# A change to a kernel

A Trainium2 kernel in Tile. Each change is traced through the code before it is run; then its result is given, and at the end why.

## The inputs

From the reference program:

~~~python
D_MODEL = 2048
BATCH = 1
SEQ = 512
DEPTH = 1
GRID_W = 64
MIX_DIM = D_MODEL
CONV_DIM = MIX_DIM // 2
NA_HEADS = 16
NA_HEAD_DIM = 64
NA_DIM = NA_HEADS * NA_HEAD_DIM
CONV_K = 31
WIN_H = 8
WIN_W = 16
IN_COLS = 2 * CONV_DIM + 3 * NA_DIM
D_FF = 5632
FFN_K = 3
EPS = 1e-6
kernel_name = "hybrid_conformer_conv_natten_convffn"
_drawn_inputs = setup_inputs
def setup_inputs(seed: int = 0) -> dict:
    key = jax.random.key(seed)
    ks = jax.random.split(key, 18)
    L = DEPTH
    def nrm(k, shape, scale):
        return jax.random.normal(k, shape, jnp.float32) * scale
    return {
        "x": nrm(ks[0], (BATCH, SEQ, D_MODEL), 1.0),
        "attn_norm_g": 1.0 + nrm(ks[1], (L, D_MODEL), 0.02),
        "w_in": nrm(ks[2], (L, D_MODEL, IN_COLS), D_MODEL ** -0.5),
        "conv_dw_w": nrm(ks[3], (L, CONV_K, CONV_DIM), CONV_K ** -0.5),
        "conv_dw_b": nrm(ks[4], (L, CONV_DIM), 0.02),
        "conv_ln_g": 1.0 + nrm(ks[5], (L, CONV_DIM), 0.02),
        "conv_ln_b": nrm(ks[6], (L, CONV_DIM), 0.02),
        "rpb": nrm(ks[7], (L, NA_HEADS, 2 * WIN_H - 1, 2 * WIN_W - 1), 0.1),
        "conv_out_g": 1.0 + nrm(ks[8], (L, CONV_DIM), 0.02),
        "na_out_g": 1.0 + nrm(ks[9], (L, NA_DIM), 0.02),
        "w_out": nrm(ks[10], (L, MIX_DIM, D_MODEL), MIX_DIM ** -0.5),
        "ffn_norm_g": 1.0 + nrm(ks[11], (L, D_MODEL), 0.02),
        "w_up": nrm(ks[12], (L, D_MODEL, 2 * D_FF), D_MODEL ** -0.5),
        "ffn_dw_w": nrm(ks[13], (L, FFN_K, 2 * D_FF), FFN_K ** -0.5),
        "ffn_dw_b": nrm(ks[14], (L, 2 * D_FF), 0.02),
        "w_down": nrm(ks[15], (L, D_FF, D_MODEL), D_FF ** -0.5),
        "final_norm_g": 1.0 + nrm(ks[16], (D_MODEL,), 0.02),
    }
def setup_inputs(seed=0):
    import zlib
    import numpy as np
    out = dict(_drawn_inputs(seed))
    spreads = {}
    factors = {'conv_dw_b': 2.711,
     'conv_ln_g': 4.234,
     'conv_ln_b': 4.912,
     'conv_out_g': 5.575,
     'na_out_g': 5.259,
     'ffn_norm_g': 5.03,
     'ffn_dw_b': 5.051,
     'final_norm_g': 2.902}
    for name, (base, spread) in spreads.items():
        noise = np.random.default_rng([zlib.crc32(name.encode()), seed]).standard_normal(out[name].shape)
        drawn = base * np.exp(spread * noise) if base else spread * noise
        out[name] = __import__('jax').numpy.asarray(drawn.astype(out[name].dtype))
    for name, factor in factors.items():
        out[name] = (out[name] * factor).astype(out[name].dtype)
    return out
~~~

## The kernel

This version passes the check below.

~~~python
from contextlib import ExitStack, contextmanager
import numpy as np
import concourse.bass as bass
import concourse.tile as tile
from concourse import mybir
from concourse.masks import make_identity
from concourse._compat import with_exitstack
F32 = mybir.dt.float32
F32R = mybir.dt.float32r
AF = mybir.ActivationFunctionType
ALU = mybir.AluOpType
AX = mybir.AxisListType
P = 128
D = 2048
S = 512
GW = 64
CONV = 1024
HEADS = 16
DH = 64
NA = 1024
CK = 31
WH = 8
WW = 16
FF = 5632
EPS = 1e-6
KD = D // P
NC_ = CONV // P
NP_ = HEADS // 2
NF = FF // P
U = 8
PAD = CK // 2
KW = 32
BLK = 16
NB = GW // BLK
KC0 = [0, 8, 24, 32]
H = S // 2
CH = 4
NCH = NF // CH
NT = 79
NR = 7
AHEAD = 3
STAT_AT = 1
TICK = 8
IDLE = 9
NW = 4
NEG = -1.0e30
ORDER = "avaaqaaqavqaaqqqqq"
NORM_AT = 3
RA_AFTER = 6
PCOLS = [("g1", KD), ("dww", NC_ * CK), ("dwb", NC_), ("lng", NC_), ("lnb", NC_), ("cog", NC_),
         ("nag", NC_), ("g2", KD), ("fww", 2 * NF * 3), ("fwb", 2 * NF), ("g3", KD)]
POFF = {}
_o = 0
for _n, _w in PCOLS:
    POFF[_n] = _o
    _o += _w
NPAR = _o
@with_exitstack
def layer(ctx: ExitStack, tc: tile.TileContext, xT, w_in, w_v, w_out, w_up, w_down, par, tab, out):
    nc = tc.nc
    consts = ctx.enter_context(tc.tile_pool(name="consts", bufs=1))
    wpool = ctx.enter_context(tc.tile_pool(name="w", bufs=3))
    tp = ctx.enter_context(tc.tile_pool(name="t", bufs=NT))
    sm = ctx.enter_context(tc.tile_pool(name="sm", bufs=2))
    dram = ctx.enter_context(tc.tile_pool(name="dram", bufs=1, space=bass.MemoryType.DRAM))
    psm = ctx.enter_context(tc.tile_pool(name="psm", bufs=3, space=bass.MemoryType.PSUM))
    psa = ctx.enter_context(tc.tile_pool(name="psa", bufs=1, space=bass.MemoryType.PSUM))
    @contextmanager
    def shifted(by):
        at = tc.cur_priority
        tc.cur_priority = max(at + by, 0)
        yield
        tc.cur_priority = at + (tc.cur_priority - max(at + by, 0))
    def t2(name, dt=F32):
        return tp.tile([P, S], dt, tag="t2k", name=name)
    def t4(shape, name):
        return wpool.tile(shape, F32, tag="raw", name=name, bufs=NR)
    pin = tc.keep_in_program_order
    g1 = consts.tile([P, KD], F32, name="g1")
    pin(nc.scalar.dma_start(g1, par[:, POFF["g1"]:POFF["g1"] + KD]))
    prm = consts.tile([P, NPAR], F32, name="prm")
    def pc(name, i):
        o = POFF[name] + i
        return prm[:, o:o + 1]
    ones = consts.tile([P, P], F32, name="ones")
    nc.vector.memset(ones, 1.0)
    ident = consts.tile([P, P], F32, name="ident")
    make_identity(nc, ident)
    def raw_unit(src, n):
        raw = t4([P, U * P], "raw")
        return raw, nc.sync.dma_start(raw[:, :n], src)
    def parts(raw, n):
        hi = wpool.tile([P, U * P], F32R, tag="whi", name="whi", bufs=NW)
        lo = wpool.tile([P, U * P], F32R, tag="wlo", name="wlo", bufs=NW)
        i = nc.scalar.activation(hi[:, :n], raw[:, :n], AF.Copy)
        j = nc.vector.tensor_sub(lo[:, :n], raw[:, :n], hi[:, :n].bitcast(F32))
        return hi, lo, i, j
    def unit(src, n):
        return parts(raw_unit(src, n)[0], n)[:2]
    def mm3(ps, w, wk, mh, ml, start, stop):
        hi, lo = w[:2]
        a = slice(wk * P, (wk + 1) * P)
        nc.tensor.matmul(ps, hi[:, a], mh, start=start, stop=False)
        nc.tensor.matmul(ps, hi[:, a], ml, start=False, stop=False)
        return nc.tensor.matmul(ps, lo[:, a], mh, start=False, stop=stop)
    steps, asteps = [], []
    def tick(behind):
        for todo in (steps, asteps):
            while todo:
                try:
                    with tc.issue_after(behind.ins):
                        next(todo[0])
                    break
                except StopIteration:
                    todo.pop(0)
    plan, made = [], []
    def weights():
        at = weights.at
        weights.at += 1
        while len(made) < min(at + 1 + AHEAD, len(plan)):
            made.append(plan[len(made)]())
        return made[at]
    weights.at = 0
    def split(src, g, name):
        h, l = t2(name + "h", F32R), t2(name + "l", F32R)
        nc.scalar.activation(h, src, AF.Copy, scale=g)
        nc.vector.scalar_tensor_tensor(l, src, g, h.bitcast(F32), op0=ALU.mult, op1=ALU.subtract)
        return h, l
    def sum_sq(acc, src, first, to=slice(0, S)):
        if first:
            nc.scalar.activation(acc, src, AF.Square)
        else:
            q = t2("sq")[:, to]
            nc.scalar.activation(q, src, AF.Square)
            nc.vector.tensor_add(acc, acc, q)
    def rsqrt_steps(accs, n, name, to=slice(0, S), keep=True, col=None):
        if not isinstance(accs, tuple):
            accs = accs,
        m = (to.stop - to.start) // P
        bank = lambda: (psa.tile([P, 2, S], F32, tag="sc", name="st")[:, 0] if col is None else
                        psa.tile([P, S], F32, tag="po", name="st"))
        ps = bank()
        for i in range(m):
            for acc in accs:
                nc.tensor.matmul(ps[:, i:i + 1], acc[:, to.start + i * P:to.start + (i + 1) * P], ones[:, 0:1],
                                 start=acc is accs[0], stop=acc is accs[-1])
        v, r, y = (sm.tile([P, S // P], F32, tag="rs" + c, name="rs" + c)[:, :m] for c in "vry")
        nc.vector.tensor_scalar(v, ps[:, :m], 1.0 / n, EPS, op0=ALU.mult, op1=ALU.add)
        nc.scalar.activation(r, v, AF.Sqrt)
        nc.vector.reciprocal(r, r)
        nc.vector.scalar_tensor_tensor(y, r, -0.5, r, op0=ALU.mult, op1=ALU.mult)
        nc.vector.tensor_mul(y, y, v)
        nc.vector.scalar_tensor_tensor(y, y, 1.5, r, op0=ALU.add, op1=ALU.mult)
        if col is not None:
            nc.vector.tensor_copy(col, y)
        dg = t2("dg")
        for i in range(m):
            nc.vector.tensor_scalar(dg[:, i * P:(i + 1) * P], ident, y[:, i:i + 1], None, op0=ALU.mult)
        yield
        ps = bank()
        nc.tensor.matmul(ps[:, :m * P], ones, dg[:, :m * P], start=True, stop=True)
        if not keep:
            return ps[:, :m * P]
        res = t2(name)
        nc.scalar.activation(res[:, to], ps[:, :m * P], AF.Copy)
        return res
    def rsqrt_value(g):
        while True:
            try:
                next(g)
            except StopIteration as e:
                return e.value
    xs, x1 = [], []
    acc1 = t2("acc1")
    early = [[], []]
    def piece(u, j, c0, c1):
        if c0 == 0:
            early[j].append((t4([P, U * P], "raw"), wpool.tile([P, U * P], F32R, tag="whi", name="whi", bufs=NW),
                             wpool.tile([P, U * P], F32R, tag="wlo", name="wlo", bufs=NW)))
        n = (NC_, 0)[j]
        raw, hi, lo = (t[:, c0 * P:c1 * P] for t in early[j][u])
        pin(nc.sync.dma_start(raw, w_in[n, :, (u * U + c0) * P:(u * U + c1) * P]))
        pin(nc.scalar.activation(hi, raw, AF.Copy))
        pin(nc.vector.tensor_sub(lo, raw, hi.bitcast(F32)))
    idle = consts.tile([P, 1], F32, name="idle")
    pin(nc.scalar.activation(idle, ones[:, 0:1], AF.Square))
    ps = psa.tile([P, S], F32, tag="po", name="idle")
    for _ in range(IDLE):
        pin(nc.tensor.matmul(ps[:, :P], ones, ones, start=True, stop=True))
    pieces = {k: [(u, j, c0, c1) for j in range(2)]
              for k, u, c0, c1 in ((0, 0, 0, 2), (2, 0, 2, 4), (4, 0, 4, 8), (6, 1, 0, 4), (9, 1, 4, 8))}
    for k in range(KD):
        x1.append(t2("x"))
        last = pin(nc.sync.dma_start(x1[k], xT[k]))
        h, l = t2("xh", F32R), t2("xl", F32R)
        pin(nc.scalar.activation(h, x1[k], AF.Copy, scale=g1[:, k:k + 1]))
        pin(nc.vector.scalar_tensor_tensor(l, x1[k], g1[:, k:k + 1], h.bitcast(F32), op0=ALU.mult, op1=ALU.subtract))
        xs.append((h, l))
        for c in pieces.get(k, ()):
            piece(*c)
    with tc.issue_after(last.ins):
        nc.sync.dma_start(prm, par)
    a_, q_ = iter(range(NC_)), iter(range(NP_))
    v_ = iter(range(2))
    for step in ORDER:
        if step == "v":
            i = next(v_)
            for u in range(KD // 2):
                plan.append(lambda i=i, u=u: unit(w_v[i, u], U * P))
            continue
        i = next(a_ if step == "a" else q_)
        for n in ((NC_ + i, i) if step == "a" else (2 * NC_ + j * NP_ + i for j in range(2))):
            for u in range(KD // U):
                plan.append(lambda n=n, u=u: unit(w_in[n, :, u * U * P:(u + 1) * U * P], U * P))
    del plan[:4]
    for half in range(2):
        for d in range(KD):
            plan.append(lambda half=half, d=d: unit(w_out[half, d], U * P))
    rstd, late = [], []
    rcol = consts.tile([P, S // P], F32, name="rcol")
    def stats1():
        for k in range(KD):
            sum_sq(acc1, x1[k], k == 0)
            if k % 4 == 3:
                yield
        for _ in range(STAT_AT):
            yield
        rstd.append((yield from rsqrt_steps(acc1, D, "rstd1", col=rcol)))
    steps.append(stats1())
    def project(n):
        ps = psm.tile([P, S], F32, tag="mm", name="pj")
        for u in range(KD // U):
            w = weights()
            for k in range(U):
                kk = u * U + k
                m = mm3(ps, w, k, xs[kk][0], xs[kk][1], kk == 0, kk == KD - 1)
                if k % TICK == TICK - 1:
                    tick(m)
            while late and rstd:
                late.pop(0)()
        return ps
    vts = []
    def project_values():
        h = len(vts)
        if h == 0:
            both = psa.tile([P, 2, S], F32, tag="sc", name="pv")
            ps = [both[:, 0], both[:, 1]] + [psm.tile([P, S], F32, tag="mm", name="pv") for _ in range(2)]
        else:
            while late:
                late.pop(0)()
            ps = ([psa.tile([P, S], F32, tag="tr", name="pv", bufs=2)] +
                  [psm.tile([P, S], F32, tag="mm", name="pv") for _ in range(3)])
        for u in range(KD // 2):
            w = weights()
            for c in range(2):
                kk = 2 * u + c
                a = slice(c * S, (c + 1) * S)
                for i in range(S // P):
                    xh, xl = (x[:, i * P:(i + 1) * P] for x in xs[kk])
                    nc.tensor.matmul(ps[i], xh, w[0][:, a], start=kk == 0, stop=False)
                    nc.tensor.matmul(ps[i], xh, w[1][:, a], start=False, stop=False)
                    m = nc.tensor.matmul(ps[i], xl, w[0][:, a], start=False, stop=kk == KD - 1)
                if h == 0:
                    tick(m)
            while late and rstd:
                late.pop(0)()
        vd = dram.tile([S, S], F32, name=f"vd{h}")
        for i in range(S // P):
            t = t2("v")
            nc.scalar.activation(t, ps[i], AF.Copy, scale=rcol[:, i:i + 1])
            nc.sync.dma_start(vd[i * P:(i + 1) * P], t)
        by = vd.rearrange("(r c) d -> r c d", c=GW)
        vt = []
        for b in range(NB):
            for ch in range(2):
                vt.append(t2("vt"))
                for r in range(4):
                    nc.sync.dma_start(vt[-1][r * KW:(r + 1) * KW], by[4 * ch + r, KC0[b]:KC0[b] + KW])
        vts.append(vt)
    def project_first():
        while len(made) < AHEAD:
            made.append(plan[len(made)]())
        both = [psa.tile([P, S], F32, tag="tr", name="pj", bufs=2) for _ in range(2)]
        for kk in range(KD):
            for j in range(2):
                m = mm3(both[j], early[j][kk // U][1:], kk % U, xs[kk][0], xs[kk][1], kk == 0, kk == KD - 1)
            if kk % 4 == 3:
                tick(m)
        return both
    ys, ypair = [], []
    def glu(i):
        pg, pv = project_first() if i == 0 else (project(NC_ + i), project(i))
        late.append(lambda: gated(i, pg, pv))
    def gated(i, pg, pv):
        g = t2("gate")
        nc.vector.tensor_mul(g, pg, rstd[0])
        nc.scalar.activation(g, g, AF.Sigmoid)
        nc.vector.tensor_mul(g, g, rstd[0])
        h = t2("ch")
        nc.vector.tensor_mul(h, pv, g)
        with shifted(600):
            if i % 2 == 0:
                ypair.append(t4([P, 2, S], "y"))
            y = ypair[-1][:, i % 2]
            o = POFF["dww"] + i * CK
            nc.vector.tensor_scalar(y, h, prm[:, o + PAD:o + PAD + 1], pc("dwb", i), op0=ALU.mult, op1=ALU.add)
            for j in range(CK):
                if j != PAD:
                    a, b = max(PAD - j, 0), S + min(PAD - j, 0)
                    nc.vector.scalar_tensor_tensor(y[:, a:b], h[:, a + j - PAD:b + j - PAD], prm[:, o + j:o + j + 1],
                                                   y[:, a:b], op0=ALU.mult, op1=ALU.add)
            ys.append(y)
    ma, ra = [], []
    def group_a():
        yield
        yield
        acc = t2("acc")
        nc.vector.tensor_add(acc, ys[0], ys[1])
        for i in range(2, NC_):
            nc.vector.tensor_add(acc, acc, ys[i])
        yield
        ps = psa.tile([P, 2, S], F32, tag="sc", name="st")[:, 0]
        nc.tensor.matmul(ps, ones, acc, start=True, stop=True)
        mu = t2("mu")
        nc.vector.tensor_scalar(mu, ps, 1.0 / CONV, None, op0=ALU.mult)
        acc = t2("acc")
        for i in range(NC_):
            nc.vector.tensor_sub(ys[i], ys[i], mu)
            sum_sq(acc, ys[i], i == 0)
        yield
        yield
        r = yield from rsqrt_steps(acc, CONV, "rln")
        acc = t2("acc")
        for i in range(NC_):
            nc.vector.tensor_mul(ys[i], ys[i], r)
            nc.scalar.activation(ys[i], ys[i], AF.Silu, scale=pc("lng", i), bias=pc("lnb", i))
            ma.append(split(ys[i], pc("cog", i), "ma"))
        for i in range(NC_):
            sum_sq(acc, ys[i], i == 0)
        for _ in range(RA_AFTER):
            yield
        ra.append((yield from rsqrt_steps(acc, CONV, "ra")))
    aos = []
    acc_na = t2("accna")
    def grid(t, c0, w):
        return t.rearrange("p (r c) -> p r c", c=GW)[:, :, c0:c0 + w]
    def qkv(p):
        got = []
        for j, nm in enumerate("qk"):
            ps = project(2 * NC_ + j * NP_ + p)
            if nm == "q":
                t = t2(nm)
                by = "p (r b c) -> p r b c"
                nc.vector.tensor_mul(t.rearrange("p (b r c) -> p r b c", b=NB, r=WH),
                                     ps.rearrange(by, b=NB, r=WH), rstd[0].rearrange(by, b=NB, r=WH))
            else:
                t = t2(nm)
                nc.vector.tensor_mul(t, ps, rstd[0])
            got.append(t)
        return got
    def attend(p, q, k):
        hps = [slice(j * DH, (j + 1) * DH) for j in range(2)]
        vt = vts[p * 2 // NP_]
        cols = [slice(p % (NP_ // 2) * P + j * DH, p % (NP_ // 2) * P + (j + 1) * DH) for j in range(2)]
        po = psa.tile([P, S], F32, tag="po", name="po")
        soft = []
        def scores(b0):
            both = psa.tile([P, 2, 2, 2 * P], F32, tag="sc", name="sc")
            for i in range(2):
                b = b0 + i
                for j, hp in enumerate(hps):
                    m = nc.tensor.matmul(both[:, j, i, :], q[hp, b * P:(b + 1) * P], grid(k, KC0[b], KW)[hp],
                                         start=True, stop=True)
                    if i or j:
                        pin(m)
            for j in range(2):
                tb = t2("tab").rearrange("p (i k) -> p i k", i=2)
                i = nc.sync.dma_start(tb, tab[2 * p + j][:, b0 // 2:b0 // 2 + 2])
                if p == 0:
                    pin(i)
                s = t2("s").rearrange("p (i k) -> p i k", i=2)
                nc.vector.scalar_tensor_tensor(s, both[:, j], DH ** -0.5, tb, op0=ALU.mult, op1=ALU.add)
                nm = sm.tile([P, 2], F32, tag="nm", name="nm")
                nc.vector.tensor_reduce(nm, s, axis=AX.X, op=ALU.max, negate=True)
                su = sm.tile([P, 2], F32, tag="su", name="su")
                for i in range(2):
                    nc.scalar.activation(s[:, i], s[:, i], AF.Exp, bias=nm[:, i:i + 1], accum_out=su[:, i:i + 1])
                nc.vector.reciprocal(su, su)
                for i in range(2):
                    nc.scalar.activation(s[:, i], s[:, i], AF.Copy, scale=su[:, i:i + 1])
                soft.append(s)
        pts = []
        def turn():
            pts.clear()
            for j in range(2):
                s = soft.pop(0)
                ps = psa.tile([P, 4, P], F32, tag="tr", name="trp", bufs=2)
                for i in range(2):
                    for ch in range(2):
                        m = nc.tensor.transpose(ps[:, 2 * i + ch, :], s[:, i, ch * P:(ch + 1) * P], ident)
                        if i or j or ch:
                            pin(m)
                pt = t2("pt").rearrange("p (c k) -> p c k", c=4)
                nc.scalar.activation(pt, ps, AF.Copy)
                pts.append(pt)
        def values(b0):
            for i in range(2):
                b = b0 + i
                for ch in range(2):
                    for j in (1, 0):
                        hp = hps[j]
                        m = nc.tensor.matmul(grid(po, b * BLK, BLK)[hp], vt[2 * b + ch][:, cols[j]],
                                             pts[j][:, 2 * i + ch, :], start=(ch == 0), stop=(ch == 1))
                        if (i, ch, j) != (0, 0, 1):
                            pin(m)
        scores(0)
        yield
        yield
        turn()
        scores(2)
        yield
        values(0)
        yield
        turn()
        yield
        values(2)
        ao = t2("ao")
        nc.scalar.activation(ao, po, AF.Copy)
        aos.append(ao)
        sum_sq(acc_na, ao, p == 0)
    p, n = -1, 0
    for step in ORDER:
        if step == "v":
            project_values()
            continue
        if step == "a":
            if n < 2:
                with tc.issue_after(last.ins):
                    glu(n)
            else:
                glu(n)
            n += 1
            continue
        p += 1
        steps.append(attend(p, *qkv(p)))
        if p == NORM_AT:
            asteps.append(group_a())
    x2 = []
    for d in range(KD):
        xk = t2("x2")
        nc.sync.dma_start(xk, xT[d])
        x2.append(xk)
    def out_half(m, read):
        for d in range(KD):
            w = weights()
            ps = psm.tile([P, S], F32, tag="mm", name="po2")
            for k in range(U):
                i = mm3(ps, w, k, m[k][0], m[k][1], k == 0, k == U - 1)
            tick(i)
            read(d, ps)
    mb, wait = [], []
    def norm_b():
        r = yield from rsqrt_steps(acc_na, NA, "rna")
        for i in range(NP_):
            nc.vector.tensor_mul(aos[i], aos[i], r)
            mb.append(split(aos[i], pc("nag", i), "mb"))
            if i % 2:
                yield
    def read_a(d, ps):
        wait.append((d, ps))
        while ra and wait:
            d, ps = wait.pop(0)
            t = t2("oa")
            nc.vector.tensor_mul(t, ps, ra[0])
            nc.vector.tensor_add(x2[d], x2[d], t)
    steps.append(norm_b())
    assert len(ma) == NC_
    out_half(ma, read_a)
    assert not steps and not asteps and not wait
    sq2 = [dram.tile([P, S], F32, name=f"sq2{i}") for i in range(2)]
    xd = [dram.tile([P, S], F32, name=f"x2d{d}") for d in range(KD)]
    comb = [[] for _ in range(7)]
    def halves(src, c):
        t = t2("xc", F32R)
        nc.scalar.activation(t[:, :H], src, AF.Copy)
        nc.vector.tensor_sub(t[:, H:], src, t[:, :H].bitcast(F32))
        comb[c].append(t)
    def after(d, ps):
        nc.vector.tensor_add(x2[d], x2[d], ps)
        nc.sync.dma_start(xd[d], x2[d])
        q = t2("sq")
        nc.scalar.activation(q, x2[d], AF.Square)
        if d < 2:
            nc.gpsimd.dma_start(sq2[d], q)
        else:
            nc.gpsimd.dma_start(sq2[d % 2], q, accum_op=ALU.add)
        if d % 2 == 0:
            return
        b = []
        for i in (d - 1, d):
            t = t2("b")
            nc.scalar.activation(t, x2[i], AF.Copy, scale=pc("g2", i))
            b += [t[:, :H], t[:, H:]]
        b11, b12, b21, b22 = b
        t = t2("t")
        t1, t2_ = t[:, :H], t[:, H:]
        nc.vector.tensor_sub(t1, b11, b12)
        nc.vector.scalar_tensor_tensor(t2_, b22, -1.0, t1, op0=ALU.mult, op1=ALU.subtract)
        t = t2("t")
        t3, t4_ = t[:, :H], t[:, H:]
        nc.vector.tensor_sub(t3, b22, b12)
        nc.vector.scalar_tensor_tensor(t4_, t2_, -1.0, b21, op0=ALU.mult, op1=ALU.subtract)
        for c, f in enumerate((t4_, t1, t3, b11, t2_, b21, b22)):
            halves(f, c)
    rstd2 = []
    fwn = consts.tile([P, 3 * NF], F32, name="fwn")
    with tc.issue_after(last.ins):
        nc.vector.tensor_scalar(fwn, prm[:, POFF["fww"] + 3 * NF:POFF["fww"] + 6 * NF], -1.0, None, op0=ALU.mult)
    def stats2():
        acc2, q = t2("acc2"), t2("sq")
        nc.sync.dma_start(acc2, sq2[0])
        nc.sync.dma_start(q, sq2[1])
        yield
        nc.vector.tensor_add(acc2, acc2, q)
        rstd2.append((yield from rsqrt_steps(acc2, D, "rstd2")))
    def factors(f):
        def load(q):
            a[q] = raw_unit(w_up[f, q], U * P)[0]
            return a[q]
        def make(c):
            if c == 0:
                return load(A22)
            if c == 1:
                a["s"] = t4([P, U * P], "ws")
                add(a["s"], load(A21), a[A22])
            elif c == 2:
                add(a[A21], a[A21], load(A11))
                return a[A21]
            elif c == 3:
                return a[A11]
            elif c == 4:
                add(a["s"], a["s"], a[A11])
            elif c == 5:
                return load(A12)
            else:
                add(a["s"], a["s"], a[A12])
            return a["s"]
        a = {}
        return [lambda c=c: parts(make(c), U * P)[:2] for c in range(7)]
    A11, A21, A22, A12 = range(4)
    add = nc.vector.tensor_add
    def down_units(c, i, at):
        n = U // CH
        if not c:
            return ()
        if c < NCH - 1:
            return {3: (4 * i,), 6: (4 * i + n,)}.get(at, ())
        return {(1, 3): (0,), (1, 6): (2,), (2, 3): (4,), (2, 6): (6,), (3, 6): range(8, KD, n)}.get((i, at), ())
    def down_weights(f0, d0):
        return w_down[:, (f0 * KD + d0 * CH) * P:(f0 * KD + d0 * CH + U) * P]
    for c in range(NCH):
        for i in range(CH):
            for at, make in enumerate(factors(c * CH + i)):
                plan.append(make)
                for d0 in down_units(c, i, at):
                    plan.append(lambda c=c, d0=d0: unit(down_weights((c - 1) * CH, d0), U * P))
    out_half(mb, after)
    steps.append(stats2())
    def up(f, between):
        def product(c):
            w = weights()
            ps = (psa.tile([P, S], F32, tag="po", name="pu") if c == 6 else
                  psm.tile([P, S], F32, tag="mm", name="pu"))
            for k in range(U):
                hi, lo = (w[i][:, k * P:(k + 1) * P] for i in range(2))
                m = comb[c][k]
                wide = lambda: nc.tensor.matmul(ps, hi, m, start=k == 0, stop=k == U - 1)
                low = lambda: nc.tensor.matmul(ps[:, H:], lo, m[:, :H], start=False, stop=False)
                if k < U - 1:
                    wide()
                    i = low()
                else:
                    low()
                    i = wide()
            tick(i)
            between(c)
            return ps[:, :H], ps[:, H:]
        def copy(to, ps):
            nc.scalar.activation(to, ps, AF.Copy)
        def pair(name):
            return t2(name).rearrange("p (i t) -> p i t", i=2)
        def both(x):
            return x.unsqueeze(1).broadcast_to([P, 2, H])
        vv, low = pair("vv"), pair("pl")
        for i in range(2):
            m, l = product(i)
            copy(vv[:, i], m)
            copy(low[:, i], l)
        m7, l = product(2)
        add(vv, vv, low)
        low = pair("pl")
        copy(low[:, 0], l)
        m1, l = product(3)
        copy(low[:, 1], l)
        uu, v = pair("uu"), pair("vl")
        u, u2 = uu[:, 0], uu[:, 1]
        add(u2, m7, low[:, 0])
        add(v, vv, both(u2))
        m6, l = product(4)
        add(u, m1, low[:, 1])
        low = pair("pl")
        copy(low[:, 0], l)
        add(u2, u, m6)
        m2, l = product(5)
        add(u2, u2, low[:, 0])
        add(v, v, both(u2))
        add(vv[:, 1], vv[:, 1], u2)
        low, g = pair("pl"), pair("g")
        copy(low[:, 0], l)
        add(g[:, 0], u, m2)
        m3, l = product(6)
        copy(low[:, 1], l)
        add(g[:, 1], vv[:, 1], m3)
        add(g, g, low)
        g, v = (t.rearrange("p i t -> p (i t)") for t in (g, v))
        return g, v
    def up_apart(f, between):
        def product(c):
            w = weights()
            ps = (psa.tile([P, S], F32, tag="po", name="pu") if c == 6 else
                  psm.tile([P, S], F32, tag="mm", name="pu"))[:, :H]
            for k in range(U):
                m = comb[c][k]
                i = mm3(ps, w, k, m[:, :H], m[:, H:], k == 0, k == U - 1)
            tick(i)
            between(c)
            return ps
        vv, v, uu, g = (t2(n).rearrange("p (i t) -> p i t", i=2) for n in ("vv", "vl", "uu", "g"))
        both = lambda x: x.unsqueeze(1).broadcast_to([P, 2, H])
        for i in range(2):
            nc.scalar.activation(vv[:, i], product(i), AF.Copy)
        u, u2 = uu[:, 0], uu[:, 1]
        add(v, vv, both(product(2)))
        nc.scalar.activation(u, product(3), AF.Copy)
        add(u2, u, product(4))
        add(v, v, both(u2))
        add(vv[:, 1], vv[:, 1], u2)
        add(g[:, 0], u, product(5))
        add(g[:, 1], vv[:, 1], product(6))
        return tuple(t.rearrange("p i t -> p (i t)") for t in (g, v))
    def conv3(a, n):
        y = t2("uy")
        o = POFF["fww"] + 3 * n
        w, o = (prm, o) if n < NF else (fwn, o - POFF["fww"] - 3 * NF)
        nc.scalar.activation(y, a, AF.Identity, scale=w[:, o + 1:o + 2], bias=pc("fwb", n))
        nc.vector.scalar_tensor_tensor(y[:, 1:], a[:, :S - 1], w[:, o:o + 1], y[:, 1:], op0=ALU.mult, op1=ALU.add)
        nc.vector.scalar_tensor_tensor(y[:, :S - 1], a[:, 1:], w[:, o + 2:o + 3], y[:, :S - 1],
                                       op0=ALU.mult, op1=ALU.add)
        return y
    def hidden(f, between):
        g, v = (up_apart if f < CH else up)(f, between)
        nc.vector.tensor_mul(g, g, rstd2[0])
        nc.vector.tensor_mul(v, v, rstd2[0])
        g, v = conv3(g, f), conv3(v, NF + f)
        nc.scalar.activation(g, g, AF.Silu)
        nc.vector.tensor_mul(g, g, v)
        return g
    def in_two(g):
        h, l = t2("hh", F32R), t2("hl", F32R)
        nc.scalar.activation(h, g, AF.Copy)
        nc.vector.tensor_sub(l, g, h.bitcast(F32))
        return h, l
    def down(hs, ds, wide=False):
        for d0 in ds:
            w = weights()
            for d in range(d0, d0 + U // CH):
                ps = (psm.tile([P, S], F32, tag="mm", name="pd") if wide and d % 5 > 1 else
                      psa.tile([P, S], F32, tag="tr", name="pd", bufs=2))
                for k in range(CH):
                    mm3(ps, w, (d - d0) * CH + k, *hs[k], k == 0, k == CH - 1)
                t = t2("pdc")
                nc.scalar.activation(t, ps, AF.Copy)
                nc.gpsimd.dma_start(xd[d], t, accum_op=ALU.add)
    pend = None
    for c in range(NCH):
        hs = []
        for i in range(CH):
            last = c == NCH - 1 and i == CH - 1
            hs.append(hidden(c * CH + i, lambda at: None if last else down(pend, down_units(c, i, at))))
        hs = [in_two(h) for h in hs]
        if not last:
            pend = hs
    n = CH
    x2, ws = [], []
    def reload(d):
        x2.append(t2("x2"))
        nc.sync.dma_start(x2[d], xd[d])
    def last_weights(d0):
        raw, _ = raw_unit(down_weights(NF - CH, d0), U * P)
        for i in range(2):
            h, l = t2("dh", F32R), t2("dl", F32R)
            o = slice(i * n * P, (i + 1) * n * P)
            nc.scalar.activation(h, raw[:, o], AF.Copy)
            nc.vector.tensor_sub(l, raw[:, o], h.bitcast(F32))
            ws.append((h, l))
    for d in range(KD // 2):
        reload(d)
    for d in down_units(NCH - 1, CH - 1, 6):
        down(pend, (d,), wide=True)
        last_weights(len(ws))
        last_weights(len(ws))
    for d in range(KD // 2, KD):
        reload(d)
    def finish(d, r, to, apart=False):
        o = t2("fin").rearrange("p (i t) -> p i t", i=2)
        for i in range(2):
            x, g = x2[d + i][:, to], pc("g3", d + i)
            if apart:
                nc.scalar.activation(x, x, AF.Copy, scale=g)
                nc.gpsimd.tensor_mul(o[:, i], x, r)
            else:
                nc.vector.scalar_tensor_tensor(o[:, i], x, g, r, op0=ALU.mult, op1=ALU.mult)
        nc.sync.dma_start(out[d:d + 2, :, to].rearrange("d p t -> p d t"), o)
    def half(to, between):
        acc = t2("acc3")
        for d in range(KD):
            ps = psm.tile([P, S], F32, tag="mm", name="pd")[:, to]
            for k in range(n):
                mm3(ps, ws[d], k, hs[k][0][:, to], hs[k][1][:, to], k == 0, k == n - 1)
            nc.vector.tensor_add(x2[d][:, to], x2[d][:, to], ps)
            if d < KD - 1:
                sum_sq(acc[:, to], x2[d][:, to], d == 0, to=to)
            else:
                q = t2("sq")
                nc.scalar.activation(q[:, to], x2[d][:, to], AF.Square)
            between(d)
        return rsqrt_steps((acc, q), D, "rstd3", to=to, keep=False)
    h0, h1 = slice(0, H), slice(H, S)
    stats, todo = half(h0, lambda d: None), list(range(0, KD, 2))
    r0 = []
    def first_half(d):
        if d == 0:
            next(stats)
        elif d == 2:
            try:
                next(stats)
            except StopIteration as e:
                r0.append(e.value)
        elif d > 2 and d % 5 != 4 and todo:
            finish(todo.pop(0), r0[0], h0)
    r = rsqrt_value(half(h1, first_half))
    assert not todo
    rb = t2("rb")[:, h1]
    nc.scalar.activation(rb, r, AF.Copy)
    for d in range(0, KD, 2):
        apart = d in (2, 8)
        finish(d, rb if apart else r, h1, apart)
def _cols(a):
    return np.asarray(a).reshape(-1, P).T
def _units(w):
    k, n = w.shape
    return w.reshape(k // P, P, n // P, P).transpose(2, 1, 0, 3).reshape(n // P, P, k)
def kernel(**inputs):
    import concourse.bacc as bacc
    from concourse.bass_utils import run_bass_kernel_spmd
    a = {n: np.asarray(v) for n, v in inputs.items()}
    xT = np.ascontiguousarray(a["x"][0].T).reshape(KD, P, S)
    w_in = np.ascontiguousarray(_units(a["w_in"][0][:, :2 * CONV + 2 * NA]))
    wv = a["w_in"][0][:, 2 * CONV + 2 * NA:].reshape(KD // 2, 2, P, 2, S)
    w_v = np.ascontiguousarray(wv.transpose(3, 0, 2, 1, 4).reshape(2, KD // 2, P, 2 * S))
    wo = a["w_out"][0]
    w_out = np.stack([_units(wo[:CONV]), _units(wo[CONV:])])
    w_up = _units(a["w_up"][0])
    wd = a["w_down"][0]
    w_down = np.concatenate([_units(wd[f * P:(f + CH) * P]).transpose(1, 0, 2).reshape(P, -1)
                             for f in range(0, NF, CH)], axis=1)
    wu = w_up.reshape(2, NF, P, KD // 2, 2, P).transpose(1, 0, 4, 2, 3, 5).reshape(NF, 4, P, U * P)
    w_up = np.ascontiguousarray(wu[:, [0, 2, 3, 1]])
    par = np.concatenate([
        _cols(a["attn_norm_g"][0]),
        a["conv_dw_w"][0].T.reshape(NC_, P, CK).transpose(1, 0, 2).reshape(P, -1),
        _cols(a["conv_dw_b"][0]), _cols(a["conv_ln_g"][0]), _cols(a["conv_ln_b"][0]),
        _cols(a["conv_out_g"][0]), _cols(a["na_out_g"][0]), _cols(a["ffn_norm_g"][0]),
        a["ffn_dw_w"][0].T.reshape(2 * NF, P, 3).transpose(1, 0, 2).reshape(P, -1),
        _cols(a["ffn_dw_b"][0]), _cols(a["final_norm_g"])], axis=1)
    rpb = a["rpb"][0]
    qr, qc = np.divmod(np.arange(P), BLK)
    kr, kc = np.divmod(np.arange(2 * P), KW)
    tab = np.full((HEADS, 3, P, 2 * P), NEG, rpb.dtype)
    for kind, b in ((0, 0), (1, 1), (2, 3)):
        c = b * BLK + qc[:, None]
        k = KC0[b] + kc[None, :]
        start = np.clip(c - WW // 2, 0, GW - WW)
        q_, k_ = np.nonzero((k >= start) & (k < start + WW))
        tab[:, kind, q_, k_] = rpb[:, kr[k_] - qr[q_] + WH - 1, (k - c)[q_, k_] + WW - 1]
    tab = np.ascontiguousarray(tab.transpose(0, 2, 1, 3))
    arrays = {"xT": xT, "w_in": w_in, "w_v": w_v, "w_out": w_out, "w_up": w_up, "w_down": w_down,
              "par": np.ascontiguousarray(par), "tab": tab}
    nc = bacc.Bacc("TRN2", target_bir_lowering=False, num_devices=1, dynamic_dma_scratch_size=1024)
    args = [nc.dram_tensor(f"in_{n}", v.shape, mybir.dt.from_np(v.dtype), kind="ExternalInput").ap()
            for n, v in arrays.items()]
    out = nc.dram_tensor("out_T", (KD, P, S), F32, kind="ExternalOutput").ap()
    with tile.TileContext(nc) as tc:
        layer(tc, *args, out)
    r = run_bass_kernel_spmd(nc, [{f"in_{n}": v for n, v in arrays.items()}], core_ids=[0])
    return np.asarray(r.results[0]["out_T"]).reshape(D, S).T[None]
~~~

## The check

Each version is built for the chip and then run in the instruction-level simulator with its race detector on. The run must end, and the outputs must be finite and agree with the reference within bounds. A version can fail by a data race, a semaphore race, a deadlock, NaN or inf, wrong values, a read of memory that it has not written, or a refusal by the build. The simulator fills memory that was never written with NaN and refuses most reads of bytes that still belong to an earlier tile. Tile gives a tile its slot at its first write; tiles of one tag take their slots in the order in which the code first writes them, while other ready work may be reordered; a deadlock over slots is found when the kernel is built.

## Change 1, to the kernel above

~~~diff
--- before.py
+++ after.py
@@ -44,9 +44,10 @@
 IDLE = 9
 NW = 4
 NEG = -1.0e30
-ORDER = "avaaqaaqavqaaqqqqq"
+ORDER = "avaaqaaqaavqaqqqqq"
 NORM_AT = 3
-RA_AFTER = 6
+PART = 4
+RA_AFTER = 1
 PCOLS = [("g1", KD), ("dww", NC_ * CK), ("dwb", NC_), ("lng", NC_), ("lnb", NC_), ("cog", NC_),
          ("nag", NC_), ("g2", KD), ("fww", 2 * NF * 3), ("fwb", 2 * NF), ("g3", KD)]
 POFF = {}
@@ -327,7 +328,8 @@
         for i in range(NC_):
             nc.vector.tensor_sub(ys[i], ys[i], mu)
             sum_sq(acc, ys[i], i == 0)
-        yield
+            if i % PART == PART - 1:
+                yield
         yield
         r = yield from rsqrt_steps(acc, CONV, "rln")
         acc = t2("acc")
@@ -335,8 +337,12 @@
             nc.vector.tensor_mul(ys[i], ys[i], r)
             nc.scalar.activation(ys[i], ys[i], AF.Silu, scale=pc("lng", i), bias=pc("lnb", i))
             ma.append(split(ys[i], pc("cog", i), "ma"))
+            if i % PART == PART - 1:
+                yield
         for i in range(NC_):
             sum_sq(acc, ys[i], i == 0)
+            if i % PART == PART - 1:
+                yield
         for _ in range(RA_AFTER):
             yield
         ra.append((yield from rsqrt_steps(acc, CONV, "ra")))
~~~

### Trace

1. The hunks, in order.
 - `ORDER` changes, altering the `plan` sequence and the use of tags `mm`, `tr`, `raw`, `whi`, `wlo`.
 - `PART = 4` is new, and `RA_AFTER` goes from 6 to 1.
 - In `group_a`, the centring loop over `ys` yields inside, and one later yield goes.
 - The normalise/Silu/`split` loop and the `sum_sq` loop gain yields. They touch `ys`, `ma`, `acc`, `r`, tag `t2k`.

2. Does the new `ORDER` exhaust an iterator? `avaaqaaqaavqaqqqqq` has 18 letters: a at 1, 3, 4, 6, 7, 9, 10, 13 (8); v at 2, 11; q at 5, 8, 12, 14 to 18 (8). The plan loop and the run loop walk the same string. `del plan[:4]` still removes the first a's four units, which `project_first` takes from `early`. The weights stay aligned.

3. Are values ready for attention? `vt = vts[p * 2 // NP_]` takes index 1 from p=4. The second v is step 11 and p=4 is step 15. For p=2, 3 index 0 is used. Closed.

4. PSUM at the second v: an a stands before it with `pg`, `pv` in two of three `mm` banks. `while late: late.pop(0)()` issues their readers first, and `rstd` was filled long before. The other banks come from `tr`. `attend(1)` is queued after step 8, and steps 9 and 10 give 8 ticks against the 6 nexts it needs, so it is finished. For consecutive a's, `project` takes the third `mm` bank and pops `late` after its first unit. No cycle there.

5. Tag `raw`, 7 slots: `ypair` for i=6 is now opened by the a at step 10 instead of step 12. Four pairs leave 3 slots for weight loads, each freed by its own `parts`. The pair's first write needs `h`, hence projections whose weights were made earlier. The low priority of `shifted(600)` delays but adds no backward dependence. `hi`/`lo` hold AHEAD+1 = 4 = `NW`, unchanged.

6. Are all `ys` listed when `group_a` sums them? The eighth a is step 13, and its `late` entry pops in step 14's first unit. `group_a` is appended after `qkv(3)`, at step 14. All eight exist.

7. Does `group_a` finish in time? p=4..7 give 2 projections x 2 units x 1 tick each = 16 ticks. New nexts: 1 and 2 idle; 3 sum; 4 mean and i=0..3; 5 i=4..7; 6 the plain yield; 7 first part of `rsqrt_steps`; 8 second part and `ma` 0..3; 9 `ma` 4..7; 10 and 11 `sum_sq`; 12 `RA_AFTER`; 13 first part; 14 `ra` appended. The old code also ended at 14. `assert len(ma) == NC_` holds from tick 9 and `asteps` is empty before `out_half`.

8. Does splitting change the arithmetic? `mu`, `acc` and `r` are generator locals. `sum_sq(acc, ys[i], i == 0)` initialises only at i=0. The second `acc` is another tile, first written at tick 10 after all Silu results. In-place changes to `ys[i]` happen once per i, and no other generator touches `ys`. Values match the old order.

9. Is a PSUM slot held across a new yield? Tag `sc` has one slot. The mean's `ps` is last read by the `tensor_scalar` into `mu`, before next 4's yield. The second rsqrt bank is copied to `res` before the `ma` loop begins. `scores` reads `both` inside its own step. `group_a` holds no bank over a new yield. The `rs*` tiles are used up before the inner yield.

10. Tag `t2k`, 79 slots: do longer lifetimes overflow? At ticks 4 to 5 `mu` and `acc` are held while no `ma` exists, so there are fewer tiles than later. At tick 9 there are `ma` 16 and `r`, with no second `acc` yet. At tick 11: xs 32, second values 8, `rstd` and `acc_na` 2, `ma` 16, `acc` and `sq` 2, making 60. `attend(4)` ends at this tick, so `aos` is 5. `attend(5)` starts with q, k, two s and up to two tab; the next q is 1. That is about 72, under 79. At tick 16 `aos` is 6 with `ra`, two q/k tiles, a further q, and similar temporaries, again near 72. `x2` comes after the last read of `xs`. Closed.

11. Before step 14, `attend(2)` is queued after step 12 and gets 8 ticks in steps 13 and 14, ending before `attend(3)` is queued. From there the `steps` queue runs as before, so `norm_b` and the final asserts meet the same state.

12. New instructions: none of a new kind; operands, engines and memories are unchanged. `issue_after` adds edges only to an earlier matmul, so splitting the generator makes no backward edge.

13. Weighing: no fault found. The riskiest access is `ys[i]` times `r` for i=4..7, read one tick after `r` was made. It closes because `r` keeps its slot until that last accessor and the count stays under 79. The forecast is a pass, with slot pressure the residual doubt.

Verdict before the run: it passes the check (chance of passing: 91 in 100).

### Result

The version passed the check.

## Why change 1 passed

A near version deadlocked:

~~~text
DeadlockException: Deadlock detected!
Tile po2_4194 (needed by I-4195, InstMatmult from kernel.py::104) is waiting for a slot of tag 'mm' of pool 'psm' (bufs=3); all of that tag's slots are held by po2_4025, po2_4062, po2_4136.
Tile whi_4251 (needed by I-4253, InstActivation from kernel.py::96) is waiting for a slot of tag 'whi' (without tag= or offset=, a tile's tag is its name) of pool 'w' (bufs=4); all of that tag's slots are held by whi_4021, whi_4058, whi_4132, whi_4190.
[cut]
~~~

From that version to this one:

~~~diff
--- before.py
+++ after.py
@@ -47,5 +47,5 @@
 ORDER = "avaaqaaqaavqaqqqqq"
 NORM_AT = 3
-PART = 2
+PART = 4
 RA_AFTER = 1
 PCOLS = [("g1", KD), ("dww", NC_ * CK), ("dwb", NC_), ("lng", NC_), ("lnb", NC_), ("cog", NC_),
~~~

The easiest place to break is the first `out_half`. `read_a` puts each `po2` bank into `wait` and reads it only `while ra and wait`, and tag `mm` has three slots. So `ra` must be appended by the tick of d=2, because `tick(i)` comes before `read(d, ps)`.

After `asteps.append(group_a())`, the last four `q` steps give 4 x 2 x 2 = 16 ticks. The tick of d=2 is therefore the 19th.

With `PART = 4`, `group_a` has 2+1+2+1+1+2+2+1+1 = 13 yields. `ra` arrives at next 14, before `out_half` starts, as with the old `RA_AFTER = 6`. The cut to `RA_AFTER = 1` pays for the added yields.

With `PART = 2`, each of the three loops yields four times. That makes 19 yields, so `ra` arrives at next 20, the tick of d=3. That tick follows d=3's matmuls, which need a fourth `mm` slot while three banks wait for `ra`. The message shows this: `po2_4194` waits and three `po2` tiles hold the tag. The `whi` line is likely the same stall, since the held weights belong to matmuls that cannot run.

`assert len(ma) == NC_` would not catch it, as `ma` is full at next 13. The rule, slots held until their readers run, comes from the code and the message.

On a chip. No chip run of this version is shown, and a pass in the simulator leaves that open.

The trace in hindsight. The forecast was right. Step 7 decided it: 16 ticks against 14 nexts, both confirmed on recount. It never says that `wait` would hold the three `mm` banks if `ra` came late.

Step 4 is false in "The other banks come from `tr`": the second `project_values` takes one `tr` bank and three `mm` banks, which the popped `late` readers must free.

Step 12's "splitting the generator makes no backward edge" is true of the `issue_after` edges, but it does not cover slot waits: at `PART = 2` the added yields put `ra` behind d=3's matmuls while their bank waits on `ra`'s readers.

Step 13 leaves slot pressure as the doubt. The pass settles that for this build, and the near run shows that the tick count was the closer risk.

To carry over. When yields are added to a generator that a fixed number of ticks drives, count its nexts against the ticks before the first consumer, plus those that the consumer's held PSUM slots allow; here `ra` was due by next 19.
